# A change to a kernel

A Trainium2 kernel in Tile. Each change is traced through the code before it is run; then its result is given, and at the end why.

## The inputs

From the reference program:

~~~python
D_MODEL = 2048
BATCH = 1
SEQ = 256
DEPTH = 1
N_META = 16
EPS = 1e-6
HEAD_DIM = 64
N_Q_HEADS = 16
N_KV_HEADS = 2
GROUP = N_Q_HEADS // N_KV_HEADS
WINDOW = 128
BLOCK = 128
Q_DIM = N_Q_HEADS * HEAD_DIM
KV_DIM = N_KV_HEADS * HEAD_DIM
LRU_WIDTH = 1024
LRU_BLOCKS = 16
LRU_BW = LRU_WIDTH // LRU_BLOCKS
CONV_W = 4
LRU_C = 8.0
IN_DIM = Q_DIM + 2 * KV_DIM + 2 * LRU_WIDTH
MIX_DIM = Q_DIM + LRU_WIDTH
PEER_HEADS = 8
N_KEYS = 128
N_EXPERTS = N_KEYS * N_KEYS
PEER_TOPK = 16
PEER_DK = 256
PEER_DK_HALF = PEER_DK // 2
PEER_CHUNK = 128
kernel_name = "hymba_swa_rglru_peer_block"
_drawn_inputs = setup_inputs
def setup_inputs(seed: int = 0) -> dict:
    key = jax.random.key(seed)
    ks = jax.random.split(key, 24)
    f32 = jnp.float32
    def nrm(k, shape, scale):
        return jax.random.normal(k, shape, f32) * scale
    def gain(k, shape):
        return 1.0 + 0.02 * jax.random.normal(k, shape, f32)
    u_a = jax.random.uniform(ks[10], (DEPTH, LRU_WIDTH), f32, 0.9, 0.999)
    sig_l = u_a ** (1.0 / LRU_C)
    lru_lambda = jnp.log(sig_l) - jnp.log1p(-sig_l)
    return {
        "x": jax.random.normal(ks[0], (BATCH, SEQ, D_MODEL), f32),
        "meta_tokens": nrm(ks[1], (N_META, D_MODEL), 1.0),
        "norm_mix_g": gain(ks[2], (DEPTH, D_MODEL)),
        "w_in": nrm(ks[3], (DEPTH, D_MODEL, IN_DIM), D_MODEL ** -0.5),
        "b_in": nrm(ks[4], (DEPTH, IN_DIM), 0.02),
        "sinks": nrm(ks[5], (DEPTH, N_Q_HEADS), 0.5),
        "conv_w": nrm(ks[6], (DEPTH, CONV_W, LRU_WIDTH), CONV_W ** -0.5),
        "conv_b": nrm(ks[7], (DEPTH, LRU_WIDTH), 0.02),
        "w_r": nrm(ks[8], (DEPTH, LRU_BLOCKS, LRU_BW, LRU_BW), LRU_BW ** -0.5),
        "b_r": nrm(ks[9], (DEPTH, LRU_BLOCKS, LRU_BW), 0.02),
        "w_i": nrm(ks[11], (DEPTH, LRU_BLOCKS, LRU_BW, LRU_BW), LRU_BW ** -0.5),
        "b_i": nrm(ks[12], (DEPTH, LRU_BLOCKS, LRU_BW), 0.02),
        "lru_lambda": lru_lambda,
        "gn_attn_g": gain(ks[13], (DEPTH, Q_DIM)),
        "gn_lru_g": gain(ks[14], (DEPTH, LRU_WIDTH)),
        "w_out": nrm(ks[15], (DEPTH, MIX_DIM, D_MODEL), MIX_DIM ** -0.5),
        "norm_ffn_g": gain(ks[16], (DEPTH, D_MODEL)),
        "peer_wq": nrm(ks[17], (DEPTH, D_MODEL, PEER_HEADS * PEER_DK), D_MODEL ** -0.5),
        "peer_sub_keys": nrm(ks[18], (DEPTH, PEER_HEADS, 2, N_KEYS, PEER_DK_HALF), PEER_DK_HALF ** -0.5),
        "peer_u": nrm(ks[19], (DEPTH, N_EXPERTS, D_MODEL), D_MODEL ** -0.5),
        "peer_v": nrm(ks[20], (DEPTH, N_EXPERTS, D_MODEL), 0.5),
        "final_norm_g": gain(ks[21], (D_MODEL,)),
    }
def setup_inputs(seed=0):
    import zlib
    import numpy as np
    out = dict(_drawn_inputs(seed))
    spreads = {}
    factors = {'sinks': 7.096, 'b_r': 5.897, 'b_i': 4.55, 'final_norm_g': 2.764}
    for name, (base, spread) in spreads.items():
        noise = np.random.default_rng([zlib.crc32(name.encode()), seed]).standard_normal(out[name].shape)
        drawn = base * np.exp(spread * noise) if base else spread * noise
        out[name] = __import__('jax').numpy.asarray(drawn.astype(out[name].dtype))
    for name, factor in factors.items():
        out[name] = (out[name] * factor).astype(out[name].dtype)
    return out
~~~

## The kernel

This version passes the check below. Parts that the changes do not touch are left out, as marked.

~~~python
from contextlib import ExitStack
import concourse.bass as bass
import concourse.tile as tile
from concourse import mybir
from concourse.masks import make_identity
from concourse._compat import with_exitstack
F32 = mybir.dt.float32
F32R = mybir.dt.float32r
I32 = mybir.dt.int32
U32 = mybir.dt.uint32
AF = mybir.ActivationFunctionType
ALU = mybir.AluOpType
# ... lines 13 to 15 left out
D = 2048
KD = 16
NM = 16
S = 256
T = NM + S
EPS = 1e-6
NEG = -1e30
LOW = -3.0e38
NKEY = 128
NH = 8
TOPK = 16
G1, G2, CW, CB, BR, BI, LAM, GNR, GNA, BIN = 0, 16, 32, 64, 72, 80, 88, 96, 104, 112
NPAR = 138
XB, KB_, VB, QB, GB = 0, 8, 9, 10, 18
NBS = [16, 8, 5, 4, 3, 2, 2, 2]
OFFS = [0, 16, 24, 29, 33, 36, 38, 40]
NCAND = 50
# ... lines 33 to 39 stand in the diff
    V, SC, PE, GP = nc.vector, nc.scalar, nc.tensor, nc.gpsimd
    cst = ctx.enter_context(tc.tile_pool(name="cst", bufs=1))
    st = ctx.enter_context(tc.tile_pool(name="st", bufs=4))
    dr = ctx.enter_context(tc.tile_pool(name="dr", bufs=1, space=DRAM))
    h2_d = dr.tile([128, KD, S], F32, name="h2_d")
# ... lines 45 to 51 stand in the diff
    epsc = cst.tile([128, 1], F32, name="epsc")
    c8 = cst.tile([128, 8], F32, name="c8")
    rs2c = cst.tile([128, 2], F32, name="rs2c")
    sinks = cst.tile([128, 16], F32, name="sinks")
    def pcol(base, i):
        return par[:, base + i:base + i + 1]
    def bcast(ap, shape):
# ... lines 59 to 64 stand in the diff
    def at(slot, fn):
        later.setdefault(slot, []).append(fn)
    def load(src):
        raw = st.tile([128, 1024], F32, tag="raw", name="raw", bufs=3)
        nc.sync.dma_start(raw, src)
        return raw
    def split(raw):
        out = []
# ... lines 73 to 81 stand in the diff
        for k in range(8):
            hi, lo = parts[k // 4]
            c = slice(128 * (k % 4), 128 * (k % 4) + 128)
            PE.matmul(acc, hi[:, c], xh[:, k0 + k, :], start=first and k == 0, stop=False)
            PE.matmul(acc, hi[:, c], xl[:, k0 + k, :], start=False, stop=False)
            PE.matmul(acc, lo[:, c], xh[:, k0 + k, :], start=False, stop=last and k == 7)
    def acc_tile():
        return ps.tile([128, 512], F32, tag="acc", name="acc", bufs=4)
# ... lines 90 to 104 stand in the diff
        p = aux_tile()
        PE.matmul(p[:, :n], ones, ssq, start=True, stop=True)
        sd = pool.tile([128, T], F32, tag="sd", name="sd", bufs=1)
        SC.activation(sd[:, :n], p[:, :n], AF.Sqrt, bias=epsc, scale=1.0 / width)
        V.reciprocal(dst, sd[:, :n])
    f2x, f1x, f0x = ExitStack(), ExitStack(), ExitStack()
    f2 = f2x.enter_context(tc.tile_pool(name="f2", bufs=1))
    f1 = f1x.enter_context(tc.tile_pool(name="f1", bufs=1))
    f0 = f0x.enter_context(tc.tile_pool(name="f0", bufs=1))
    hT = f2.tile([128, KD, T], F32, tag="t3", name="hT")
    xgh = f0.tile([128, KD, T], F32R, name="xgh")
    xgl = f0.tile([128, KD, T], F32R, name="xgl")
    rstd1 = f0.tile([128, T], F32, name="rstd1")
    rstd2 = f2.tile([128, S], F32, name="rstd2")
    ss2 = f2.tile([128, S], F32, name="ss2")
    ssA = f1.tile([128, S], F32, name="ssA")
    ssL = f1.tile([128, S], F32, name="ssL")
    rsA = f1.tile([128, S], F32, name="rsA")
    rsL = f1.tile([128, S], F32, name="rsL")
    masks = f1.tile([128, T], F32, name="masks")
    mask0 = f1.tile([128, NM + 128], F32, name="mask0")
    bd = f1.tile([128, 2, 8, 128], F32, tag="mah", name="bd")
    kT = f1.tile([128, T], F32, name="kT")
    vT = f1.tile([128, T], F32, name="vT")
    vz = f1.tile([128, 3, 2, 128], F32, name="vz")
    xp = f1.tile([128, 2, T + 3], F32, name="xp")
    mLh = f1.tile([128, 8, S], F32R, name="mLh")
    mLl = f1.tile([128, 8, S], F32R, name="mLl")
    mAl = f1.tile([128, 8, S], F32R, name="mAl")
    t1 = f2.tile([128, 2, 8, T], F32, tag="t1", name="lru1")
# ... lines 135 to 146 stand in the diff
        nc.sync.dma_start(hT[:, 12:16, :], hT_d[:, 12:16, :])
    def xg(k):
        SC.activation(xgh[:, k, :], hT[:, k, :], AF.Copy, scale=pcol(G1, k))
# ... lines 150 to 156 stand in the diff
        GP.memset(xp, 0.0)
        GP.memset(bd, 0.0)
        for i, wd in enumerate((wr_d, wi_d)):
            for e in range(2):
                GP.dma_start(bd[64 * e:64 * e + 64, i, :, 64 * e:64 * e + 64],
                             wd[:, e].rearrange("b c d -> c b d"))
        GP.memset(vz, 0.0)
        GP.memset(masks, 0.0)
        GP.affine_select(out=masks[:, NM:NM + 128], in_=masks[:, NM:NM + 128], pattern=[[1, 128]],
                         compare_op=ALU.is_ge, fill=NEG, base=-1, channel_multiplier=-1)
        GP.affine_select(out=masks[:, NM + 128:], in_=masks[:, NM + 128:], pattern=[[-1, 128]],
# ... lines 168 to 184 stand in the diff
        V.scalar_tensor_tensor(sp[1], lam, -1.0, lam, ALU.mult, ALU.max)
        SC.activation(sp[1], sp[1], AF.Exp, scale=-1.0)
        V.tensor_scalar(sp[2], sp[1], 2.0, None, ALU.add)
        V.reciprocal(sp[2], sp[2])
        V.tensor_tensor(sp[1], sp[1], sp[2], ALU.mult)
        V.tensor_tensor(sp[2], sp[1], sp[1], ALU.mult)
        V.tensor_scalar(sp[3], sp[2], 1.0 / 17, 1.0 / 15, ALU.mult, ALU.add)
        for d in (13, 11, 9, 7, 5, 3, 1):
            V.tensor_tensor(sp[3], sp[3], sp[2], ALU.mult)
            V.tensor_scalar(sp[3], sp[3], 1.0 / d, None, ALU.add)
        V.tensor_tensor(sp[3], sp[3], sp[1], ALU.mult)
        V.scalar_tensor_tensor(sp[3], sp[3], 2.0, sp[0], ALU.mult, ALU.add)
        V.tensor_scalar(c8, sp[3], -8.0, None, ALU.mult)
# ... lines 198 to 204 stand in the diff
            x = xp[:, b % 2, :]
            evict(acc, XB + b, 0, x[:, 3:])
            c = tC[:, b, :]
            V.tensor_scalar(c, x[:, 0:T], pcol(CW, b), pcol(CB, b), ALU.mult, ALU.add)
            for tap in range(1, 4):
                V.scalar_tensor_tensor(c, x[:, tap:tap + T], pcol(CW, tap * 8 + b), c, ALU.mult, ALU.add)
        return post
    def lru_gates(b):
# ... lines 213 to 227 stand in the diff
    CH = [(0, NM), (NM, 128), (NM + 128, 128)]
    def v_rows():
        for c, (o, n) in enumerate(CH):
            p = aux_tile()
            PE.transpose(p[:n, :128], vT[:, o:o + n], ident)
            for e in range(2):
                V.tensor_copy(vz[:n, c, e, 64 * e:64 * e + 64], p[:n, 64 * e:64 * e + 64])
    qTs = {}
# ... lines 236 to 238 left out
    def q_post(j):
        def post(acc):
            qTs[j] = f1.tile([128, S], F32, tag="q", name="q", bufs=3)
            evict(acc, QB + j, NM, qTs[j])
        return post
    def scores(j, tb):
        nk = NM + 128 * (tb + 1)
        mk = masks if tb else mask0
        q = qTs[j]
        s = f1.tile([128, 2, T + 1], F32, tag="s", name="s", bufs=3)
        nm = f1.tile([128, 4], F32, tag="nm", name="nm", bufs=3)
        for e in range(2):
            p = aux_tile()
            PE.matmul(p[:, :nk], q[64 * e:64 * e + 64, tb * 128:tb * 128 + 128],
                      kT[64 * e:64 * e + 64, :nk], start=True, stop=True)
# ... lines 254 to 261 stand in the diff
        sTs[j, tb] = s
    def turn(j, tb):
        s = sTs.pop((j, tb))
        out = []
        for e in range(2):
            p = aux_tile()
            for c, (o, n) in enumerate(CH[:tb + 2]):
                PE.transpose(p[:n, c * 128:c * 128 + 128], s[:, e, o:o + n], ident)
            pT = f1.tile([128, 3, 128], F32, tag="pT", name="pT", bufs=4)
            V.tensor_copy(pT[:NM, 0, :], p[:NM, 0:128])
            SC.activation(pT[:, 1:tb + 2, :], p[:, 128:128 * (tb + 2)].rearrange("p (c t) -> p c t", t=128), AF.Copy)
            out.append(pT)
        pTs[j, tb] = out
    def weigh(j, tb):
        pT = pTs.pop((j, tb))
        po = aux_tile()
        for e in range(2):
            for c, (o, n) in enumerate(CH[:tb + 2]):
                PE.matmul(po[:, :128], vz[:n, c, e, :], pT[e][:n, c, :], start=(e == 0 and c == 0), stop=(e == 1 and c == tb + 1))
        if tb == 0:
            oTs[j] = f1.tile([128, S], F32, tag="o", name="o", bufs=2)
        V.tensor_copy(oTs[j][:, tb * 128:tb * 128 + 128], po[:, :128])
# ... lines 284 to 290 stand in the diff
            SC.activation(sq, o, AF.Square)
            GP.tensor_tensor(ss, ss, sq, ALU.add)
        SC.activation(mh[:, j, :], o, AF.Copy, scale=pcol(gb, j))
# ... lines 294 to 329 stand in the diff
            if n == 0:
                f0x.close()
                box["f3x"] = ExitStack()
# ... lines 333 to 355 stand in the diff
            if n == 0:
                SC.activation(ss2, h2T[:, n, :], AF.Square)
            else:
                sq = box["f3"].tile([128, S], F32, tag="sq2", name="sq2")
                SC.activation(sq, h2T[:, n, :], AF.Square)
                GP.tensor_tensor(ss2, ss2, sq, ALU.add)
            if n % 4 == 3:
                GP.dma_start(h2_d[:, n - 3:n + 1, :], h2T[:, n - 3:n + 1, :])
        return fn
    for n in range(NLEAD):
        s_ = add(wout_d[n, 1], out_first(n))
        if n == 0:
            at(s_, lambda: rstd_row(ssL, S, 1024, rsL, f1))
    for n in range(NLEAD):
        add(wout_d[n, 0], out_second(n))
    for n in range(NLEAD, KD):
        add(wout_d[n, 1], out_first(n))
        add(wout_d[n, 0], out_second(n))
    def open_wq():
        box["f3x"].close()
        f1x.close()
        xx = box["xx"] = ExitStack()
        xpool = box["xpool"] = xx.enter_context(tc.tile_pool(name="xpool", bufs=1, side="right"))
# ... lines 379 to 385 stand in the diff
        box["top"] = rp.tile([128, 2, 16, 16], F32, name="top")
        box["tix"] = rp.tile([128, 2, 16, 16], U32, name="tix")
        box["f4x"] = ExitStack()
        f4 = box["f4"] = box["f4x"].enter_context(tc.tile_pool(name="f4", bufs=2))
        box["sk"] = f4.tile([128, 16, NKEY], F32, name="skT", bufs=1)
        GP.dma_start(box["sk"], sk_d)
    def norm2():
        rstd_row(ss2, S, D, rstd2, box["f4"])
        p = aux_tile()
        for tb in range(2):
            PE.matmul(p[:, tb:tb + 1], ss2[:, tb * 128:tb * 128 + 128], ones[:, 0:1], start=True, stop=True)
        SC.activation(rs2c, p[:, 0:2], AF.Sqrt, bias=epsc, scale=1.0 / D)
        V.reciprocal(rs2c, rs2c)
    def xnorm(k):
        tm = box["f4"].tile([128, S], F32, tag="xn", name="xn")
        xh, xl = box["x"]
        V.scalar_tensor_tensor(tm, box["h2T"][:, k, :], pcol(G2, k), rstd2, ALU.mult, ALU.mult)
        SC.activation(xh[:, k, :], tm, AF.Copy)
        V.tensor_tensor(xl[:, k, :], tm, xh[:, k, :].bitcast(F32), ALU.subtract)
    def top_scores(tb, hp):
        s = box["s"][:, tb, hp, :]
        for r in range(2):
            m = box["top"][:, tb, hp, 8 * r:8 * r + 8]
            V.max(out=m, in_=s)
            V.max_index(out=box["tix"][:, tb, hp, 8 * r:8 * r + 8], in_max=m, in_values=s)
            if r == 0:
                V.match_replace(out=s, in_to_replace=m, in_values=s, imm_value=LOW)
    def key_scores(hp):
        q = box.pop(("q", hp))
        p = aux_tile()
        for tb in range(2):
            PE.matmul(p[:, tb * 128:tb * 128 + 128], q[:, tb * 128:tb * 128 + 128], box["sk"][:, hp, :], start=True, stop=True)
        SC.activation(box["s"][:, :, hp, :], p[:, :256].rearrange("p (b k) -> p b k", k=128), AF.Copy)
        for tb in range(2):
            box["tops"].append((tb, hp))
    def wq_post(hp):
        def post(acc):
            q = box["f4"].tile([128, S], F32, tag="q", name="q")
            SC.activation(q, acc, AF.Copy)
            box["q", hp] = q
        return post
# ... lines 427 to 433 stand in the diff
    at(wq0, norm2)
    for hp in range(16):
        s_ = add_block(wq_d[hp], xr_src, S, wq_post(hp))
# ... lines 437 to 450 stand in the diff
        ecan = rp.tile([128, NH, NCAND], F32, name="ecan")
        best = rp.tile([128, NH, 16], F32, name="best")
        pos = rp.tile([128, NH, 16], U32, name="pos")
        posf = rp.tile([128, NH, 16], F32, name="posf")
        es = rp.tile([128, NH, 16], F32, name="es")
        ei = rp.tile([128, NH, 16], I32, name="ei")
        e1 = rp.tile([128, NH, 16], I32, name="e1")
        zs = rp.tile([128, NH], F32, name="zs")
        eq = rp.tile([128, 16, NCAND], F32, name="eq")
        for tb in range(2):
            V.tensor_copy(ixf, tix[:, tb])
            xv = ixf.rearrange("p (h q) k -> p h q k", q=2)[:, :, 0, :]
            V.tensor_scalar(xv, xv, 128.0, None, ALU.mult)
            yield 400
            for src, dst in ((top[:, tb], cand), (ixf, ecan)):
                sv = src.rearrange("p (h q) k -> p h q k", q=2)
                a_, b_ = sv[:, :, 0, :], sv[:, :, 1, :]
                for a in range(8):
                    nb = NBS[a]
                    V.tensor_tensor(dst[:, :, OFFS[a]:OFFS[a] + nb], b_[:, :, 0:nb],
                                    bcast(a_[:, :, a:a + 1], [128, NH, nb]), ALU.add)
                V.tensor_tensor(dst[:, :, 42:50], a_[:, :, 8:16], bcast(b_[:, :, 0:1], [128, NH, 8]), ALU.add)
# ... lines 473 to 483 left out
            for h in range(NH):
# ... lines 485 to 487 left out
                V.tensor_tensor(eq, eq, bcast(ecan[:, h, None, :], [128, 16, NCAND]), ALU.mult)
                yield 900
                V.tensor_reduce(out=es[:, h, :], in_=eq, axis=AX.X, op=ALU.add)
                yield 900
            V.tensor_copy(zs, best[:, :, 0])
            V.tensor_tensor(best, best, bcast(zs[:, :, None], [128, NH, 16]), ALU.subtract)
            SC.activation(best, best, AF.Exp, scale=rs2c[:, tb:tb + 1])
# ... lines 495 to 499 left out
            yield 700
            V.tensor_reduce(out=zs, in_=best, axis=AX.X, op=ALU.add)
            V.reciprocal(zs, zs)
            V.tensor_tensor(best, best, bcast(zs[:, :, None], [128, NH, 16]), ALU.mult)
            yield 400
            p = aux_tile()
            for i, src in enumerate((es, posf, best)):
                PE.transpose(p[:, i * 128:i * 128 + 128], src.rearrange("p h k -> p (h k)"), ident)
# ... lines 508 to 515 stand in the diff
        box["wbx"] = ExitStack()
        wpb = box["wbx"].enter_context(tc.tile_pool(name="wpb", bufs=1, side="right"))
# ... lines 518 to 524 stand in the diff
        for t0 in range(0, S + 2, 2):
            if prev is not None:
                oa, ob, tt = prev
# ... lines 528 to 546 stand in the diff
                pc = p.rearrange("p t c -> p c t")
                for w, lo, hi in ((box["wA"], 0, C_A), (box["wB"], C_A, NKEY)):
                    m = min(max(k, lo), hi)
                    if m > lo:
                        d = w[:, :m - lo, q0:q0 + 4]
                        V.tensor_tensor(d, d, pc[:, lo:m, :], ALU.mult)
                    if m < hi:
                        SC.activation(w[:, m - lo:, q0:q0 + 4], pc[:, m:hi, :], AF.Copy)
                state["t"] = q0 + 4
# ... lines 556 to 561 stand in the diff
                try:
                    state["budget"] -= next(box["r"])
                except StopIteration:
                    to_gates()
                    box["gg"] = gates()
                    break
        else:
            next(box["gg"], None)
    def wslot(c):
        return box["wA"][:, c, :] if c < C_A else box["wB"][:, c - C_A, :]
    def open_a():
        box["f4x"].close()
        f2x.close()
        box["wax"] = ExitStack()
        wpa = box["wax"].enter_context(tc.tile_pool(name="wpa", bufs=1))
        box["wA"] = wpa.tile([128, C_A, S], F32, name="wA")
        box["pax"] = ExitStack()
        box["pa"] = box["pax"].enter_context(tc.tile_pool(name="pa", bufs=2))
        box["r"] = routing()
    def a_post(c):
        def post(acc):
            if c == C_A - 1 and not state["gates"]:
                for _ in box["r"]:
                    pass
                to_gates()
                box["gg"] = gates()
            w = wslot(c)
            t = state["t"]
            if t > 0:
                tm = box["pa"].tile([128, S], F32, tag="ht", name="ht")
                SC.activation(tm[:, :t], acc[:, :t], AF.Gelu_apprx_tanh)
                if t < S:
                    SC.activation(w[:, t:], acc[:, t:], AF.Gelu_apprx_tanh)
                V.tensor_tensor(w[:, :t], w[:, :t], tm[:, :t], ALU.mult)
            else:
                SC.activation(w, acc, AF.Gelu_apprx_tanh)
            state["c"] = c + 1
        return post
    x_src = lambda: box["x"]
    a0 = len(items)
    at(a0, open_a)
    for c in range(NKEY):
        s_ = add_block(u_d[c], x_src, S, a_post(c))
        at(s_ - 1, lambda: pump(PUMP))
        at(s_, lambda: pump(PUMP))
    def close_a():
        for _ in box["gg"]:
            pass
        box["pax"].close()
        ps_x.close()
        box["bx"] = ExitStack()
        pob = box["bx"].enter_context(tc.tile_pool(name="pob", bufs=1, space=PSUM, reuse_waits="tile"))
        pb = box["pb"] = box["bx"].enter_context(tc.tile_pool(name="pb", bufs=2))
        box["o"] = [[pob.tile([128, 512], F32, name=f"oacc{tb}_{q}") for q in range(4)] for tb in range(2)]
        box["hring"] = box["xpool"].tile([128, 2, 2, S], F32R, tag="xh", name="hring")
        fin = box["fin"] = box["xpool"].tile([128, 8, 512], F32, tag="xl", name="fin")
        GP.dma_start(fin[:, 0:4, :], bass.AP(tensor=fg_d.tensor, offset=fg_d.offset, ap=[[0, 128], [512, 4], [1, 512]]))
        idr = box["idr"] = pb.tile([128, 128], F32R, name="idr", bufs=1)
        V.tensor_copy(idr, ident)
        w_split(0)
    def w_split(c):
        pb = box["pb"]
        wh = pb.tile([128, 2, S], F32R, tag="wh", name="wh")
        wl = pb.tile([128, 2, S], F32R, tag="wl", name="wl")
        src = box["wA"][:, c:c + 2, :] if c < C_A else box["wB"][:, c - C_A:c - C_A + 2, :]
        SC.activation(wh, src, AF.Copy)
        V.tensor_tensor(wl, src, wh.bitcast(F32), ALU.subtract)
        box["w", c] = (wh, wl)
    def b_mm(c, hf, tb, parts, q):
        wh, wl = box["w", c - c % 2]
        ts_ = slice(tb * 128, tb * 128 + 128)
        ci = c % 2
        o = box["o"][tb][hf * 2 + q]
        vh, vl = parts[q]
        first, last = c == 0, c == NKEY - 1
        return ((o, wh[:, ci, ts_], vh, first, False), (o, wh[:, ci, ts_], vl, False, False),
                (o, wl[:, ci, ts_], vh, False, last))
    def emit(l):
        for o, a, b, s0, s1 in l:
            PE.matmul(o, a, b, start=s0, stop=s1)
    def b_half(c, hf):
        def fn(parts):
            if c < NKEY - 1:
                for tb in range(2):
                    l = [b_mm(c, hf, tb, parts, q) for q in range(2)]
                    for i in range(3):
                        emit([l[q][i] for q in range(2)])
# ... lines 649 to 654 stand in the diff
                        for h in range(2):
                            for q in range(2):
                                emit(b_mm(c, h, tb, both[h], q))
                        finish(tb)
            if c % 2 == 0 and hf == 1 and c + 2 < NKEY:
                w_split(c + 2)
            if c % 8 == 4 and hf == 0:
                residual(c // 8)
        return fn
    def residual(k):
        hr = box["pb"].tile([128, S], F32, tag="hr", name="hr")
        GP.dma_start(hr, h2_d[:, k, :])
        hh = box["hring"][:, k % 2]
        SC.activation(hh[:, 0, :], hr, AF.Copy)
        V.tensor_tensor(hh[:, 1, :], hr, hh[:, 0, :].bitcast(F32), ALU.subtract)
        def mm():
            for tb in range(2):
                for i in range(2):
                    PE.matmul(box["o"][tb][k // 4][:, (k % 4) * 128:(k % 4) * 128 + 128],
                              hh[:, i, tb * 128:tb * 128 + 128], box["idr"], start=False, stop=False)
        at(box["i"] + 3, mm)
    def finish(tb):
        pb, fin = box["pb"], box["fin"]
        zz = pb.tile([128, 8], F32, tag="zz", name="zz")
        for q in range(4):
            junk = pb.tile([128, 512], F32, tag="junk", name="junk", bufs=1)
            SC.activation(junk, box["o"][tb][q], AF.Square, accum_out=zz[:, q:q + 1])
# ... lines 682 to 690 stand in the diff
    for c in range(NKEY):
        for hf in range(2):
            add(v_d[c, :, hf * 1024:hf * 1024 + 1024], b_half(c, hf))
    start_up()
    xg(0)
    xg(1)
    nxt = split(raw0[0])
    for k in range(2, 8):
        xg(k)
    consts()
    for i, (src, fn) in enumerate(items):
# ... lines 702 to 711 stand in the diff
        for f in later.pop(i, []):
            f()
    box["bx"].close()
    box["wax"].close()
    box["wbx"].close()
    box["xx"].close()
def _layout(x, meta_tokens, norm_mix_g, w_in, b_in, sinks, conv_w, conv_b, w_r, b_r, w_i, b_i,
# ... lines 719 to 723 left out
    hT = c(h.T.reshape(KD, 128, T).transpose(1, 0, 2))
# ... lines 725 to 733 left out
    def colsT(a):
        return a.reshape(-1, 128).T
    par = c(np.concatenate([
# ... lines 737 to 745 left out
    v = c(peer_v[0].reshape(128, 128, D))
    return {
        "hT": hT, "par": par, "sink": c(sinks[0][np.array(order)]), "fg": c(final_norm_g), "win": win,
# ... lines 749 to 751 left out
def kernel(**inputs):
# ... lines 753 to 758 left out
    out = nc.dram_tensor("out", (S, D), F32, kind="ExternalOutput").ap()
# ... lines 760 to 762 left out
    return r.results[0]["out"].reshape(1, S, D)
~~~

## The check

Each version is built for the chip and then run in the instruction-level simulator with its race detector on. The run must end, and the outputs must be finite and agree with the reference within bounds. A version can fail by a data race, a semaphore race, a deadlock, NaN or inf, wrong values, a read of memory that it has not written, or a refusal by the build. The simulator fills memory that was never written with NaN and refuses most reads of bytes that still belong to an earlier tile. Tile gives a tile its slot at its first write; tiles of one tag take their slots in the order in which the code first writes them, while other ready work may be reordered; a deadlock over slots is found when the kernel is built. The race detector takes semaphore waits and drains, with what follows from them, as order. Queue order serves between TensorE's matmuls and transposes, except in the row-tile case below; on another engine it does not order a compute instruction's write after an earlier compute instruction's read, whatever the distance. It also counts as data races, when nothing orders them, two engines on one PSUM bank and 32-partition quadrant, reads included; two matmuls from different row tiles of one tiling mode into one bank and quadrant; and two Pool instructions in which different Q7 cores both read or both write the same 16 partitions, the cores being counted from each operand's start partition. A wait on an engine's compute instruction covers its earlier compute instructions. Most reads of SBUF or PSUM bytes last written under another tensor's name are refused, padding included.

## Change 1, to the kernel above

~~~diff
--- before.py
+++ after.py
@@ -33,7 +33,8 @@
 C_A = 88
 C_B = NKEY - C_A
 NLEAD = 3
-PUMP = 1100.0
+NS1 = 1
+PUMP = 1200.0
 @with_exitstack
 def trunk_kernel(ctx, tc, hT_d, par_d, sink_d, fg_d, win_d, wr_d, wi_d, wout_d, wq_d, sk_d, u_d, v_d, out_d):
     nc = tc.nc
@@ -45,7 +46,6 @@
     ps_x = ExitStack()
     ps = ps_x.enter_context(tc.tile_pool(name="ps", bufs=4, space=PSUM))
     par = cst.tile([128, NPAR], F32, name="par")
-    GP.dma_start(par, par_d)
     ident = cst.tile([128, 128], F32, name="ident")
     iota = cst.tile([128, 128], F32, name="iota")
     ones = cst.tile([128, 128], F32, name="ones")
@@ -59,6 +59,7 @@
         return ap.to_broadcast(shape)
     items = []
     later = {}
+    box = {}
     def add(src, fn):
         items.append((src, fn))
         return len(items) - 1
@@ -73,9 +74,9 @@
         for i in range(2):
             r = raw[:, 512 * i:512 * i + 512]
             hi = st.tile([128, 512], F32R, tag="hi", name="hi")
-            SC.activation(hi, r, AF.Copy)
+            box["hi"] = SC.activation(hi, r, AF.Copy)
             lo = st.tile([128, 512], F32R, tag="lo", name="lo")
-            V.tensor_tensor(lo, r, hi.bitcast(F32), ALU.subtract)
+            box["lo"] = V.tensor_tensor(lo, r, hi.bitcast(F32), ALU.subtract)
             out.append((hi, lo))
         return out
     def mm_half(acc, parts, xh, xl, k0, first, last):
@@ -90,15 +91,15 @@
     def aux_tile():
         return ps.tile([128, 512], F32, tag="aux", name="aux", bufs=4)
     def add_block(w_blk, xs, n, post):
-        box = {}
+        mine = {}
         def first(parts):
-            box["a"] = acc_tile()[:, :n]
+            mine["a"] = acc_tile()[:, :n]
             xh, xl = xs()
-            mm_half(box["a"], parts, xh, xl, 0, True, False)
+            mm_half(mine["a"], parts, xh, xl, 0, True, False)
         def second(parts):
             xh, xl = xs()
-            mm_half(box["a"], parts, xh, xl, 8, False, True)
-            post(box["a"])
+            mm_half(mine["a"], parts, xh, xl, 8, False, True)
+            post(mine["a"])
         add(w_blk[0], first)
         return add(w_blk[1], second)
     def rstd_row(ssq, n, width, dst, pool):
@@ -135,12 +136,16 @@
     t2 = f2.tile([128, 2, 8, T], F32, tag="t2", name="lru2")
     tA, tC = t1[:, 0], t1[:, 1]
     tR, tI = t2[:, 0], t2[:, 1]
-    box = {}
     raw0 = {}
+    seen = set()
     def start_up():
-        nc.sync.dma_start(hT[:, 0:2, :], hT_d[:, 0:2, :])
+        GP.memset(epsc, EPS)
+        warm = f1.tile([128, 1], F32, name="warm")
+        SC.activation(warm, epsc, AF.Copy)
+        nc.sync.dma_start(par, par_d)
+        nc.scalar.dma_start(hT[:, 0:2, :], hT_d[:, 0:2, :])
         raw0[0] = load(items[0][0])
-        nc.sync.dma_start(hT[:, 2:4, :], hT_d[:, 2:4, :])
+        nc.scalar.dma_start(hT[:, 2:4, :], hT_d[:, 2:4, :])
         nc.sync.dma_start(hT[:, 4:8, :], hT_d[:, 4:8, :])
         raw0[1] = load(items[1][0])
         nc.sync.dma_start(hT[:, 8:12, :], hT_d[:, 8:12, :])
@@ -150,7 +155,6 @@
         V.scalar_tensor_tensor(xgl[:, k, :], hT[:, k, :], pcol(G1, k), xgh[:, k, :].bitcast(F32), ALU.mult, ALU.subtract)
     def consts():
         GP.memset(ones, 1.0)
-        GP.memset(epsc, EPS)
         make_identity(nc, ident)
         GP.iota(iota, pattern=[[1, 128]], base=0, channel_multiplier=0, allow_small_or_imprecise_dtypes=True)
         GP.dma_start(sinks, bass.AP(tensor=sink_d.tensor, offset=sink_d.offset, ap=[[0, 128], [1, 16]]))
@@ -168,17 +172,22 @@
                          compare_op=ALU.is_ge, fill=NEG, base=0, channel_multiplier=1)
         GP.memset(mask0[:, :NM], 0.0)
         GP.tensor_copy(mask0[:, NM:], masks[:, NM + 128:])
-    def norm1():
-        sqa = f1.tile([128, 4, T], F32, tag="sqa", name="sqa")
-        sm = [f1.tile([128, T], F32, tag=f"sm{i}", name=f"sm{i}") for i in range(2)]
-        for k in range(0, KD, 4):
+    sm = [f1.tile([128, T], F32, tag=f"sm{i}", name=f"sm{i}") for i in range(2)]
+    def norm1(k):
+        sqa = f1.tile([128, 4, T], F32, tag="sqa", name="sqa", bufs=2)
+        with tc.issue_after(box["hi"].ins):
             SC.activation(sqa, hT[:, k:k + 4, :], AF.Square)
-            d = sm[0] if k == 0 else sm[1]
+        d = sm[0] if k == 0 else sm[1]
+        with tc.issue_after(box["lo"].ins):
             V.tensor_reduce(out=d, in_=sqa.rearrange("p k t -> p t k"), axis=AX.X, op=ALU.add)
             if k:
                 V.tensor_tensor(sm[0], sm[0], sm[1], ALU.add)
-        rstd_row(sm[0], T, D, rstd1, f1)
+        if k == 12:
+            rstd_row(sm[0], T, D, rstd1, f1)
     def decay():
+        with tc.issue_after(box["lo"].ins), tc.issue_after(box["hi"].ins):
+            decay_()
+    def decay_():
         sp = [f1.tile([128, 8], F32, name=f"sp{i}") for i in range(4)]
         lam = par[:, LAM:LAM + 8]
         V.tensor_scalar(sp[0], lam, -1.0, 0.0, ALU.mult, ALU.max)
@@ -198,7 +207,7 @@
     def evict(acc, b, lo_t, dst, func=AF.Identity):
         n = T - lo_t
         tm = f0.tile([128, T], F32, tag="evt", name="evt", bufs=2)
-        V.tensor_tensor(tm[:, :n], acc[:, lo_t:], rstd1[:, lo_t:], ALU.mult)
+        V.tensor_tensor(tm[:, :n], acc, rstd1[:, lo_t:], ALU.mult)
         SC.activation(dst, tm[:, :n], func, bias=pcol(BIN, b))
     def xb_post(b):
         def post(acc):
@@ -213,15 +222,17 @@
         for i, (dst, bb) in enumerate(((tR, BR), (tI, BI))):
             p = aux_tile()
             PE.matmul(p[:, :T], bd[:, i, b, :], tC[:, b, :], start=True, stop=True)
-            SC.activation(dst[:, b, :], p[:, :T], AF.Sigmoid, bias=pcol(bb, b))
+            box["sig"] = SC.activation(dst[:, b, :], p[:, :T], AF.Sigmoid, bias=pcol(bb, b))
         V.tensor_tensor(tC[:, b, :], tI[:, b, :], tC[:, b, :], ALU.mult)
     def lru_decay(b):
-        SC.activation(tA[:, b, :], tR[:, b, :], AF.Exp, scale=c8[:, b:b + 1])
-        SC.activation(tR[:, b, :], tR[:, b, :], AF.Tanh, scale=c8[:, b:b + 1])
+        with tc.issue_after(box["sig"].ins):
+            SC.activation(tA[:, b, :], tR[:, b, :], AF.Exp, scale=c8[:, b:b + 1])
+            box["tanh"] = SC.activation(tR[:, b, :], tR[:, b, :], AF.Tanh, scale=c8[:, b:b + 1])
         SC.activation(tI[:, b, :], tA[:, b, :], AF.Square)
         V.scalar_tensor_tensor(tR[:, b, :], tI[:, b, :], 1.0, tR[:, b, :], ALU.add, ALU.mult)
     def lru_mult(b):
-        SC.activation(tR[:, b:b + 2, :], tR[:, b:b + 2, :], AF.Sqrt, scale=-1.0)
+        with tc.issue_after(box["exp"].ins):
+            box["sqrt"] = SC.activation(tR[:, b:b + 2, :], tR[:, b:b + 2, :], AF.Sqrt, scale=-1.0)
     def lru_scan(b):
         V.tensor_tensor(tC[:, b, :], tC[:, b, :], tR[:, b, :], ALU.mult)
         V.tensor_tensor_scan(tR[:, b, :], tA[:, b, :], tC[:, b, :], 0.0, ALU.mult, ALU.add)
@@ -254,8 +265,9 @@
             V.scalar_tensor_tensor(s[:, e, :nk], p[:, :nk], 0.125, mk[:, :nk], ALU.mult, ALU.add)
         GP.tensor_copy(s[:, :, nk:nk + 1], sinks[:, 2 * j:2 * j + 2].rearrange("p (e o) -> p e o", o=1))
         V.tensor_reduce(out=nm[:, 0:2], in_=s[:, :, :nk + 1], axis=AX.X, op=ALU.max, negate=True)
-        for e in range(2):
-            SC.activation(s[:, e, :nk + 1], s[:, e, :nk + 1], AF.Exp, bias=nm[:, e:e + 1], accum_out=nm[:, 2 + e:3 + e])
+        with tc.issue_after(box["sig"].ins):
+            for e in range(2):
+                box["exp"] = SC.activation(s[:, e, :nk + 1], s[:, e, :nk + 1], AF.Exp, bias=nm[:, e:e + 1], accum_out=nm[:, 2 + e:3 + e])
         V.reciprocal(nm[:, 2:4], nm[:, 2:4])
         for e in range(2):
             V.tensor_scalar(s[:, e, :nk], s[:, e, :nk], nm[:, 2 + e:3 + e], None, ALU.mult)
@@ -284,7 +296,8 @@
         if tb == 1:
             mixed(oTs.pop(j), j, GNA, ssA, box["mAh"], mAl)
     def mixed(o, j, gb, ss, mh, ml):
-        if j == 0:
+        if id(ss) not in seen:
+            seen.add(id(ss))
             SC.activation(ss, o, AF.Square)
         else:
             sq = f1.tile([128, S], F32, tag="sq", name="sq", bufs=2)
@@ -294,36 +307,43 @@
         V.scalar_tensor_tensor(ml[:, j, :], o, pcol(gb, j), mh[:, j, :].bitcast(F32), ALU.mult, ALU.subtract)
     def gate_post(b):
         def post(acc):
-            g = f1.tile([128, S], F32, tag="g", name="g", bufs=2)
-            evict(acc, GB + b, NM, g, AF.Gelu_apprx_tanh)
-            V.tensor_tensor(g, g, tR[:, b, NM:], ALU.mult)
-            mixed(g, b, GNR, ssL, mLh, mLl)
+            g = f1.tile([128, S], F32, tag="g", name="g", bufs=4)
+            V.tensor_tensor(g, acc, rstd1[:, NM:], ALU.mult)
+            at(max(box["i"], 42 + b), lambda: gate_mix(b, g))
         return post
+    def gate_mix(b, g):
+        with tc.issue_after(box["sqrt"].ins):
+            SC.activation(g, g, AF.Gelu_apprx_tanh, bias=pcol(BIN, GB + b))
+        V.tensor_tensor(g, g, tR[:, b, NM:], ALU.mult)
+        mixed(g, b, GNR, ssL, mLh, mLl)
     xg_src = lambda: (xgh, xgl)
+    xt_src = lambda: (xgh[:, :, NM:], xgl[:, :, NM:])
     for b in range(8):
         s_ = add_block(win_d[XB + b], xg_src, T, xb_post(b))
-        at(s_ + 1, lambda b=b: lru_gates(b))
+        at(s_ + 2, lambda b=b: lru_gates(b))
     s_ = add_block(win_d[KB_], xg_src, T, lambda acc: evict(acc, KB_, 0, kT))
     s_ = add_block(win_d[VB], xg_src, T, lambda acc: evict(acc, VB, 0, vT))
     at(s_ + 1, v_rows)
-    at(2, decay)
+    at(7, decay)
+    for k in range(4):
+        at(NS1 + k // 2, lambda k=k: norm1(4 * k))
     def open_mAh():
         box["mAh"] = f1.tile([128, 8, S], F32R, tag="mah", name="mAh")
     at(18, open_mAh)
     for b in range(8):
-        at(18 + b, lambda b=b: lru_decay(b))
-        at(27 + b, lambda b=b: lru_scan(b))
+        at(18 + 2 * b, lambda b=b: lru_decay(b))
+        at(40 + b // 2, lambda b=b: lru_scan(b))
     for b in range(0, 8, 2):
-        at(26, lambda b=b: lru_mult(b))
+        at(39, lambda b=b: lru_mult(b))
     for j in range(8):
-        s_ = add_block(win_d[QB + j], xg_src, T, q_post(j))
+        s_ = add_block(win_d[QB + j], xt_src, S, q_post(j))
         for tb in range(2):
             at(s_ + 1 + tb, lambda j=j, tb=tb: scores(j, tb))
             at(s_ + 3 + tb, lambda j=j, tb=tb: turn(j, tb))
             at(s_ + 4 + tb, lambda j=j, tb=tb: weigh(j, tb))
     at(s_ + 7, lambda: rstd_row(ssA, S, 1024, rsA, f1))
     for b in range(8):
-        s_ = add_block(win_d[GB + b], xg_src, T, gate_post(b))
+        s_ = add_block(win_d[GB + b], xt_src, S, gate_post(b))
     accs = {}
     def out_first(n):
         def fn(parts):
@@ -333,23 +353,24 @@
                 box["f3"] = box["f3x"].enter_context(tc.tile_pool(name="f3", bufs=2))
                 box["xr"] = [f2.tile([128, KD, S], F32R, tag=t, name=f"xr{t}") for t in ("t1", "t2")]
                 box["h2T"] = f2.tile([128, KD, S], F32, tag="t3", name="h2T")
-            accs[n] = acc_tile().rearrange("p (h t) -> p h t", t=S)
-            mm_half(accs[n][:, 0, :], parts, box["mAh"], mAl, 0, True, True)
+            acc = acc_tile()[:, :S]
+            mm_half(acc, parts, box["mAh"], mAl, 0, True, True)
             hb = box["f3"].tile([128, S], F32, tag="hb", name="hb", bufs=4)
             GP.dma_start(hb, hT_d[:, n, NM:])
             ha = box["f3"].tile([128, S], F32, tag="ha", name="ha", bufs=4)
-            V.tensor_tensor(ha, accs[n][:, 0, :], rsA, ALU.mult)
+            V.tensor_tensor(ha, acc, rsA, ALU.mult)
             GP.tensor_tensor(ha, ha, hb, ALU.add)
-            accs[n] = (accs[n], ha)
+            accs[n] = ha
         return fn
     def out_second(n):
         def fn(parts):
-            acc, ha = accs.pop(n)
+            ha = accs.pop(n)
+            acc = acc_tile()[:, :S]
             xrh, xrl = box["xr"]
             h2T = box["h2T"]
-            mm_half(acc[:, 1, :], parts, mLh, mLl, 0, True, True)
+            mm_half(acc, parts, mLh, mLl, 0, True, True)
             hl = box["f3"].tile([128, S], F32, tag="hl", name="hl")
-            V.tensor_tensor(hl, acc[:, 1, :], rsL, ALU.mult)
+            V.tensor_tensor(hl, acc, rsL, ALU.mult)
             V.tensor_tensor(h2T[:, n, :], hl, ha, ALU.add)
             SC.activation(xrh[:, n, :], h2T[:, n, :], AF.Copy, scale=pcol(G2, n))
             V.scalar_tensor_tensor(xrl[:, n, :], h2T[:, n, :], pcol(G2, n), xrh[:, n, :].bitcast(F32), ALU.mult, ALU.subtract)
@@ -379,7 +400,7 @@
         box["x"] = [xpool.tile([128, KD, S], F32R, tag=t, name=t) for t in ("xh", "xl")]
         idp = xx.enter_context(tc.tile_pool(name="idp", bufs=1, side="right"))
         box["id"] = [idp.tile([128, S], F32, name=f"idT{i}") for i in range(2)]
-        box["g"] = [idp.tile([128, S], F32R, name=f"gT{i}") for i in range(2)]
+        box["g"] = idp.tile([128, S], F32, name="gT")
         rx = box["rx"] = ExitStack()
         rp = box["rp"] = rx.enter_context(tc.tile_pool(name="rp", bufs=1, side="right"))
         box["s"] = rp.tile([128, 2, 16, NKEY], F32, name="s_sb")
@@ -427,7 +448,8 @@
     box["tops"] = []
     def do_top():
         if box["tops"]:
-            top_scores(*box["tops"].pop(0))
+            with tc.issue_after(box["lo"].ins):
+                top_scores(*box["tops"].pop(0))
     xr_src = lambda: box["xr"]
     wq0 = len(items)
     at(wq0 - 1, open_wq)
@@ -437,14 +459,12 @@
         at(s_ + 1, lambda hp=hp: key_scores(hp))
         at(s_, lambda hp=hp: xnorm(hp))
         at(s_, do_top)
-        if hp % 2:
-            at(s_ - 1, do_top)
     state = {"c": 0, "t": 0, "budget": 0.0, "gates": False}
     def routing():
         rp, top, tix, idT = box["rp"], box["top"], box["tix"], box["id"]
-        gh, gl = box["g"]
+        gT = box["g"]
         while box["tops"]:
-            do_top()
+            top_scores(*box["tops"].pop(0))
             yield 1010
         ixf = rp.tile([128, 16, 16], F32, name="ixf")
         cand = rp.tile([128, NH, NCAND], F32, name="cand")
@@ -508,8 +528,7 @@
             sl = slice(tb * 128, tb * 128 + 128)
             V.tensor_copy(idT[0][:, sl], p[:, 0:128])
             V.tensor_copy(idT[1][:, sl], p[:, 128:256])
-            SC.activation(gh[:, sl], p[:, 256:384], AF.Copy)
-            V.tensor_tensor(gl[:, sl], p[:, 256:384], gh[:, sl].bitcast(F32), ALU.subtract)
+            SC.activation(gT[:, sl], p[:, 256:384], AF.Copy)
             yield 900
     def to_gates():
         box["rx"].close()
@@ -518,7 +537,7 @@
         box["wB"] = wpb.tile([128, C_B, S], F32, name="wB")
         state["gates"] = True
     def gates():
-        idT, (gh, gl) = box["id"], box["g"]
+        idT, gT = box["id"], box["g"]
         pa = box["pa"]
         prev = None
         p = None
@@ -528,19 +547,17 @@
                 if tt % 4 == 0:
                     p = aux_tile().rearrange("p (t c) -> p t c", c=128)
                 for i in range(2):
-                    for h in range(2):
-                        PE.matmul(p[:, tt % 4 + i, :], ob[:, h, i, :], oa[:, i, :], start=h == 0, stop=h == 1)
+                    PE.matmul(p[:, tt % 4 + i, :], ob[:, i, :], oa[:, i, :], start=True, stop=True)
             if t0 < S:
                 sl = slice(t0, t0 + 2)
-                oa = pa.tile([128, 2, 128], F32R, tag="oa", name="oa", bufs=2)
+                oa = pa.tile([128, 2, 128], F32, tag="oa", name="oa", bufs=2)
                 on = pa.tile([128, 2, 128], F32, tag="on", name="on", bufs=2)
-                ob = pa.tile([128, 2, 2, 128], F32R, tag="ob", name="ob", bufs=2)
+                ob = pa.tile([128, 2, 128], F32, tag="ob", name="ob", bufs=2)
                 io = bcast(iota[:, None, :], [128, 2, 128])
                 V.tensor_tensor(oa, io, bcast(idT[0][:, sl, None], [128, 2, 128]), ALU.is_equal)
                 V.tensor_tensor(on, io, bcast(idT[1][:, sl, None], [128, 2, 128]), ALU.is_equal)
-                for h, g in ((0, gh), (1, gl)):
-                    for i in range(2):
-                        SC.activation(ob[:, h, i, :], on[:, i, :], AF.Copy, scale=g[:, t0 + i:t0 + i + 1].bitcast(F32))
+                for i in range(2):
+                    SC.activation(ob[:, i, :], on[:, i, :], AF.Copy, scale=gT[:, t0 + i:t0 + i + 1])
             if prev is not None and prev[2] % 4 == 2:
                 q0 = prev[2] - 2
                 k = state["c"]
@@ -556,6 +573,9 @@
             prev = (oa, ob, t0) if t0 < S else None
             yield "slot"
     def pump(ns):
+        with tc.issue_after(box["lo"].ins):
+            pump_(ns)
+    def pump_(ns):
         state["budget"] = min(state["budget"] + ns, 1500.0)
         if not state["gates"]:
             while state["budget"] > 0:
@@ -649,6 +669,8 @@
             else:
                 if hf == 0:
                     box["last"] = parts
+                    warm = box["pb"].tile([128, 1], F32, name="warm", bufs=1)
+                    SC.activation(warm, box["w", c - 1][0][:, 0, 0:1].bitcast(F32), AF.Sqrt, scale=0.0)
                 else:
                     both = (box["last"], parts)
                     for tb in range(2):
@@ -682,9 +704,13 @@
         V.tensor_reduce(out=zz[:, 4:5], in_=zz[:, 0:4], axis=AX.X, op=ALU.add)
         SC.activation(zz[:, 5:6], zz[:, 4:5], AF.Sqrt, bias=epsc, scale=1.0 / D)
         V.reciprocal(zz[:, 6:7], zz[:, 5:6])
-        for q in range(4):
+        for q in (3, 0, 1, 2):
             ot = fin[:, 4 + q, :]
-            V.scalar_tensor_tensor(ot, box["o"][tb][q], zz[:, 6:7], fin[:, q, :], ALU.mult, ALU.mult)
+            if q == 3:
+                SC.activation(ot, box["o"][tb][q], AF.Copy, scale=zz[:, 6:7])
+                GP.tensor_tensor(ot, ot, fin[:, q, :], ALU.mult)
+            else:
+                V.scalar_tensor_tensor(ot, box["o"][tb][q], zz[:, 6:7], fin[:, q, :], ALU.mult, ALU.mult)
             nc.sync.dma_start(out_d[tb * 128:tb * 128 + 128, q * 512:q * 512 + 512], ot)
     b0 = len(items)
     at(b0 - 1, close_a)
@@ -702,10 +728,9 @@
         box["i"] = i
         cur = nxt
         if i == 0:
-            nxt = split(raw0[1])
             for k in range(8, KD):
                 xg(k)
-            norm1()
+            nxt = split(raw0[1])
         elif i + 1 < len(items):
             nxt = split(load(items[i + 1][0]))
         fn(cur)
~~~

### Trace

1. The diff, hunk by hunk.
 - Constants: `NS1 = 1`, and `PUMP` goes 1100 to 1200.
 - The `par` load moves from GP to sync inside `start_up`. `box = {}` moves up.
 - `split` stores `box["hi"]` and `box["lo"]`. `add_block` uses a private `mine`.
 - `start_up`: `epsc` memset, a new f1 tile `warm`, and two `hT` loads on the scalar queue.
 - `norm1` becomes `norm1(k)`, with `sqa` at bufs=2 and `sm` allocated outside. `decay` is wrapped in `issue_after`.
 - `evict` takes `acc` unsliced. Several ACT instructions gain `issue_after` edges on `sig`, `exp` and `sqrt`.
 - The gate path: `g` gets bufs=4, and a deferred `gate_mix` is added. Q and G blocks shrink to S columns through `xt_src`.
 - The schedule slots of gates, decay, norm1, lru_decay, lru_scan and lru_mult move.
 - `out_first` and `out_second` use separate `acc` tiles. `gT` becomes one F32 tile, and the gate matmuls become F32.
 - `do_top` and `pump` are wrapped. A Sqrt warm-up enters the last expert, and `finish` sends q=3 through ACT and GP.
 - The main loop at `i == 0` drops `norm1()` and runs `xg(8..15)` before `split(raw0[1])`.

2. Item numbers. Each `add_block` adds two items. XB blocks take 0..15, with second halves at 1, 3, ..., 15. K takes 16 and 17, V takes 18 and 19, Q takes 20..35, G takes 36..51, and out starts at 52. In the loop, `fn(cur)` runs first and `for f in later.pop(i, []): f()` runs after it.

3. Start-up. `GP.memset(epsc, EPS)` precedes the `SC.activation(warm, epsc, AF.Copy)` that reads it, and `warm` is never read. `par` is loaded before `xg(0)` reads `pcol(G1, 0)`. The removed memset in `consts` leaves no reader uncovered, since `start_up()` comes before every other call.

4. Who writes `rstd1` before its first read? The only printed writer is `rstd_row(sm[0], T, D, rstd1, f1)`, now under `if k == 12` in `norm1(k)`. The scheduling line is `at(NS1 + k // 2, lambda k=k: norm1(4 * k))` for k = 0..3. With NS1 = 1:
 - k=0: slot 1, `norm1(0)`.
 - k=1: slot 1, `norm1(4)`.
 - k=2: slot 2, `norm1(8)`.
 - k=3: slot 2, `norm1(12)`, which writes `rstd1`.
 The write is therefore issued after `fn` of item 2.

5. The first reader. Item 1 is `second` of `add_block(win_d[XB + 0], ...)`. It runs `mm_half(mine["a"], parts, xh, xl, 8, False, True)` and then `post(mine["a"])` at once. That post is `xb_post(0)`, whose line `evict(acc, XB + b, 0, x[:, 3:])` runs `V.tensor_tensor(tm[:, :n], acc, rstd1[:, lo_t:], ALU.mult)` with lo_t = 0 and n = 272. All 272 columns of `rstd1` are read during `fn` of item 1.

6. Could something bring the write forward? Formerly `norm1()` was called in the `i == 0` branch before `fn(cur)`, ahead of item 1. The diff removes that call. The loop at i = 0 now does `xg` for 8..15, `split(raw0[1])`, `fn(cur)` and the slot-0 functions, and no norm1 is in slot 0. At i = 1 the `elif` branch only loads and splits. Even slot 1 runs after `fn` of item 1 and only does `norm1(0)` and `norm1(4)`. Dependencies are taken from accesses in code order, so the later Reciprocal into `rstd1` becomes a write after that read, not its producer. No reordering helps: the read of item 1 must come first. The `xb_post` body has no deferral, unlike `gate_post`. The read stands without a writer.

7. Is `rstd1` otherwise filled? It is `f0.tile([128, T], F32, name="rstd1")`, a tag of its own in a bufs=1 pool. No memset or DMA of it appears in the printed lines, and the left-out ranges lie outside the start-up path. Tile gives a slot at first write, so at item 1 the tile has no written bytes at all. From item 3 on the posts find it written, so block 0 alone is hit, but `x` feeds `tC[:, 0, :]` and everything after it.

8. LRU schedule. `lru_gates(b)` at 2b+3 ends at slot 17, before `open_mAh` at 18 and before the first `mAh` write. `lru_decay(b)` at 18+2b ends at 32, and `c8` is written at 7. `lru_mult` at 39 finds `box["exp"]` set by `scores(7, 1)` at slot 37. Scans run at 40..43. These orders close.

9. Gate mixing. `gate_post(b)` runs in item 37+2b. Slots are max(37+2b, 42+b): 42, 43, 44, 45, 46, 47, 49, 51. For b=7 the `at` call is made inside `fn` of item 51, before the pop of 51, so it runs. The fifth `g` is written in item 45 and its slot's previous tile was last used in slot 42. `rstd_row(ssL, ...)` at 52 follows all of them, and `f0x.close()` at item 52 follows the last `rstd1` read at 51.

10. Shapes. For Q blocks `acc` is `[:, :256]`, `xgh[:, :, NM:]` gives 256 columns, and `rstd1[:, 16:]` is 256. XB, K and V stay at 272 with lo_t = 0. All three match.

11. The `issue_after` edges point from later traced instructions to one traced earlier on the same engine, so code order remains a valid order and no cycle appears.

12. Gate matmuls. Both operands are F32, and each slice of the aux bank has start and stop both true. A later start clears bits over the bank but not data, as the Trainium skill's page on PSUM states, and nothing accumulates afterwards. The output region of each is disjoint and survives.

13. Tail. `finish` sends q=3 from PSUM through ACT into SBUF `fin`, and GP touches SBUF only, so the operands are legal. The last warm-up reads `box["w", 126][0]`, written by `w_split(126)` after c=124, hf=1. That read has a writer.

14. Weighing. The one fault is the first-block `evict` reading all of `rstd1` while its writer is issued one item later. It is certain on every schedule and is met before any other region matters. NaN would be its consequence in a memory filled with NaN, but the read of unwritten bytes itself comes first. A refusal while building is a lesser possibility, since the tile has no slot at that read. The forecast is a read of memory never written.

Verdict before the run: it reads memory that it has not written, or goes out of bounds (chance of passing: 3 in 100).

### Result

The version read memory that it had not written, or went out of bounds.

~~~text
RuntimeError: Attempt to read data for sbuf tensor rstd1_87 (id: 17) accessed memory that's uninitialized
~~~

## Trying a fix

Steps 4 to 7 found this fault: `rstd1_87` in the message is the `rstd1` tile, read by item 1's `evict` before slot 2 writes it. With block 0's read left in item 1, all four `norm1` parts must run before item 1, and slot 0 is the last slot that does so.

~~~diff
--- before.py
+++ after.py
@@ -34,5 +34,5 @@
 C_B = NKEY - C_A
 NLEAD = 3
-NS1 = 1
+NS1 = 0
 PUMP = 1200.0
 @with_exitstack
@@ -327,5 +327,5 @@
     at(7, decay)
     for k in range(4):
-        at(NS1 + k // 2, lambda k=k: norm1(4 * k))
+        at(NS1, lambda k=k: norm1(4 * k))
     def open_mAh():
         box["mAh"] = f1.tile([128, 8, S], F32R, tag="mah", name="mAh")
~~~

Slot 0 runs `norm1(0)` to `norm1(12)` in order after item 0's matmuls, so `rstd1` is complete in code order before item 1 reads it. `ones`, `epsc`, `box["hi"]` and `box["lo"]` exist by then. The parts, the two `sqa` buffers and the ordering edges stay, and no tile is added. The remaining risk is a fault further on, in the moved LRU, gate or expert work, that the first one hid; the printed slots there look consistent. Chance of passing: 85 in 100.

The patched version passed the check.

The pass confirms that with `NS1 = 0` and without the `k // 2` term all four parts run before item 1 (`NS1 = 0` alone would have left `norm1(8)` and `norm1(12)` in slot 1, after item 1's post), and that nothing later that the check refuses was hidden behind the fault; the patched version was not run on a chip. It cures the fault. It gives up the spread of `norm1` over slots 1 and 2, but keeps the four calls, the two `sqa` buffers and the edges. Block 0's read could instead be put off behind `norm1(12)`, as `gate_post` puts off its mixing.

## Why change 1 failed

The deciding rule is the check's refusal of reads of unwritten memory, and the order that breaks it comes from the code. Before the change, the `norm1()` call in the `i == 0` branch came ahead of every post and protected them all.

A chip would be harmed too (not run): block 0 would be scaled by whatever bytes the memory held, and `tC[:, 0, :]` would carry that onward.

The trace in hindsight. The right cause was reached. Steps 4 and 5 decided it, and step 6 closed the way out through reordering; these hold. The result settles step 14's doubt about a build refusal, since the version was built and the fault came in the simulator. Step 7 leaned in part on left-out ranges for the lack of another writer, and the message bears that out. The first run stopped too early to test the later regions of steps 8 to 13; the patched version ran through them and passed, which agrees with those steps.

To carry over. When one call that produces a shared tile is split into pieces spread over later schedule slots, compare the slot of the last piece with the item whose post first reads the tile, counting that posts run inside the item and slot functions after it.
